# A change to a kernel

A Trainium2 kernel in raw Bass. Each change is traced through the code before it is run; then its result is given, and at the end why.

## The inputs

From the reference program:

~~~python
D_MODEL = 1024
BATCH = 1
SEQ = 256
DEPTH = 2
GRID_W = 64
CTX_LEN = 256
WIN_H = 8
WIN_W = 16
HD_A = 64
H_A = D_MODEL // 2 // HD_A
H_B = 4
DV_B = D_MODEL // 2 // H_B
DK_B = DV_B // 2
MLSTM_CHUNK = 64
HD_C = 128
H_C = D_MODEL // HD_C
KV_C = max(H_C // 4, 1)
Q_BLOCK = 128
ROPE_THETA = 10000.0
N_EXPERTS = 16
N_GROUPS = 4
EXP_PER_GROUP = N_EXPERTS // N_GROUPS
TOP_K = 2
D_FF_EXPERT = D_MODEL // 2
N_EVEN = (DEPTH + 1) // 2
N_ODD = DEPTH // 2
D_MIX = H_A * HD_A + H_B * DV_B
SIZES_EVEN = (H_A * HD_A, H_A * HD_A, H_A * HD_A,
              H_B * DK_B, H_B * DK_B, H_B * DV_B, H_B * DV_B, 4 * H_B)
D_IN_EVEN = sum(SIZES_EVEN)
SIZES_ODD = (H_C * HD_C, KV_C * HD_C, KV_C * HD_C)
D_IN_ODD = sum(SIZES_ODD)
EPS = 1e-6
NEG_BIG = -1e30
N_HEADS = 8
HEAD_DIM = 128
N_KV_HEADS = 2
ROPE_FRACTION_DIV = 4
ROPE_THETA_2 = 500000.0
IDX_HEADS = 8
IDX_DIM = 64
TOPK_MAX = 256
CONF_WIDTH = D_MODEL
CONF_KERNEL = 31
SC_WIDTH = D_MODEL
SC_KERNEL = 3
FFN_DIM = 2816
def setup_inputs(seed=0):
    out = dict(first_inputs(seed))
    for name, value in second_inputs(seed + 1).items():
        if name != "x":
            out[name + "_2"] = value
    return out
def setup_inputs(seed=0):
    import zlib
    import numpy as np
    out = dict(_drawn_inputs(seed))
    spreads = {}
    factors = {'na_q_norm_g': 8.0,
     'na_k_norm_g': 7.615,
     'na_rpb': 8.0,
     'gqa_q_norm_g': 5.25,
     'gqa_k_norm_g': 5.199,
     'q_norm_g_2': 5.98,
     'k_norm_g_2': 5.862,
     'conf_conv_b_2': 4.98,
     'conf_ln_b_2': 8.0,
     'ffn_conv_b_2': 4.958}
    for name, (base, spread) in spreads.items():
        noise = np.random.default_rng([zlib.crc32(name.encode()), seed]).standard_normal(out[name].shape)
        drawn = base * np.exp(spread * noise) if base else spread * noise
        out[name] = __import__('jax').numpy.asarray(drawn.astype(out[name].dtype))
    for name, factor in factors.items():
        out[name] = (out[name] * factor).astype(out[name].dtype)
    return out
~~~

## The kernel

This version passes the check below. Parts that the changes do not touch are left out, as marked.

~~~python
from contextlib import ExitStack
import numpy as np
import concourse.bass as bass
from concourse import mybir
F32 = mybir.dt.float32
BF16 = mybir.dt.bfloat16
ALU = mybir.AluOpType
ACT = mybir.ActivationFunctionType
AX = mybir.AxisListType.X
P = 128
D = 1024
KT = D // P
RING = 3
COLS = 512
EPS = 1e-6
BIG = 1e30
S_LAT = 256
S_CTX = 256
LT = S_LAT // P
CT = S_CTX // P
GRID_W = 64
ROWS = S_LAT // GRID_W
H_A, HD_A = 8, 64
H_B, DK_B, DV_B = 4, 64, 128
# ... lines 25 to 29 left out
N_EXP, N_GROUPS, EPG = 16, 4, 4
# ... lines 31 to 33 left out
CONF_K, SC_K = 31, 3
IDX_H, IDX_D = 8, 64
TOPK = 64
WIDTHS = [[128] * 4 + [96] * 5 + [64] * 7, [96] * 4 + [64] * 12]
FIXED = 3
# ... lines 39 to 44 left out
        self.sem = sem
        self.n = 0
def build(nc, A, out):
    ctx = ExitStack()
    serial = [0]
    def sb(stack, name, shape, dt=F32):
        serial[0] += 1
        return stack.enter_context(nc.sbuf_tensor(name, shape, dt))
    def signal(name):
        return Signal(ctx.enter_context(nc.semaphore(name)))
    bank = [ctx.enter_context(nc.psum_tensor(f"bank{i}", [P, COLS], F32)) for i in range(8)]
    ring = [sb(ctx, f"ring{i}", [P, KT * COLS]) for i in range(RING)]
    x = sb(ctx, "x", [P, 4, D])
    hT = sb(ctx, "hT", [P, KT, 512])
    ident = sb(ctx, "ident", [P, P])
    ones = sb(ctx, "ones", [P, P])
# ... lines 61 to 64 left out
    stage_done = signal("stage_done")
# ... lines 66 to 80 left out
    chunks = [0]
    block = ctx.enter_context(nc.Block())
# ... lines 83 to 90 left out
            def _(eng):
                if before:
                    eng.wait_ge(stage_done.sem, before)
                fn(eng)
                eng.drain()
                eng.sem_inc(stage_done.sem, 1)
# ... lines 97 to 104 left out
        def end(self):
            stage_done.n += self.members
    def chunk(n):
        return ring[n % RING]
    def stream(parts):
        n0 = chunks[0]
# ... lines 111 to 129 left out
    used_at = {}
# ... lines 131 to 152 left out
        for dst, src in pairs:
            eng.dma_start(dst, src).then_inc(sig.sem, 16)
            sig.n += 16
    st = Stage()
    @st.scalar
    def _(act):
        load(act, cond_landed, [(cond[:, :, :], A["cond"]), (fold[:, :], A["fold"])])
        load(act, x_landed, [(x[:, CT:CT + LT, :], A["x"][0].rearrange("(m p) d -> p m d", p=P)),
                             (x[:, 0:CT, :], A["ctx"][0].rearrange("(m p) d -> p m d", p=P))])
        load(act, mod_params_landed,
             [(gcols[:, :, 0, :], A["norm_mix_cols"].rearrange("l p k -> p l k")),
              (gcols[:, :, 1, :], A["norm_ffn_cols"].rearrange("l p k -> p l k")),
              (bcols[:, :, :], A["ada_b_cols"].rearrange("l p k -> p l k"))])
    @st.gpsimd
    def _(pool):
        pool.memset(silu_c[:, :, :], 0.0)
        pool.memset(ident[:, :], 0.0)
        pool.memset(ones[:, :], 1.0)
        pool.memset(eps_col[:, :], EPS)
        pool.drain()
        pool.affine_select(out=ident[:, :], in_=ident[:, :], compare_op=ALU.not_equal, fill=1.0,
                           base=0, pattern=[[-1, P]], channel_multiplier=1)
# ... lines 175 to 262 left out
            def _(sp):
                load(sp, params_landed,
                     [(router_w[:, :, :], A["router_w_wide"].rearrange("p (k n) -> p k n", k=KT)),
                      (router_b[:, :], A["router_b"].unsqueeze(0).to_broadcast([P, N_EXP])),
                      (na_gain[:, 0:1], A["na_q_gain"]), (na_gain[:, 1:2], A["na_k_gain"]), (na_window[:, :], A["window"]),
                      (ml_gb[:, :], A["mlstm_gate_b"].to_broadcast([P, 16])),
                      (g_gain[:, 0, :], A["gqa_q_norm_g"].to_broadcast([P, HD_C])),
                      (g_gain[:, 1, :], A["gqa_k_norm_g"].to_broadcast([P, HD_C])),
                      (g_rope[:, :, :, :], A["rope_grid"])])
# ... lines 272 to 341 left out
        nt = len(tiles)
# ... lines 343 to 351 left out
            def _(pe):
                for i in range(nt):
                    pe.wait_ge(rows_scaled.sem, r0 + i + 1)
                    for k in range(KT):
                        mm = pe.transpose(bank[2 * i + k // 4][:, (k % 4) * P:(k % 4 + 1) * P], xn[:, i, k * P:(k + 1) * P],
                                          ident[:, :])
                        if k % 4 == 3:
                            mm.then_inc(bank_full.sem, 1)
# ... lines 360 to 389 left out
    def moe(l, tiles, gateb, extra, extra_free):
        widths = WIDTHS[l]
        first_row = [sum(widths[:e]) for e in range(N_EXP)]
        nt = len(tiles)
        n_tok = nt * P
        h_rows = nc.dram_tensor(f"moe_h{l}", (n_tok, D), F32, kind="Internal").ap()
        y_rows = nc.dram_tensor(f"moe_y{l}", (sum(widths), D), F32, kind="Internal").ap()
        SA, SB = 64, 32
        def sem(name):
            return ctx.enter_context(nc.semaphore(f"{name}{l}"))
        with ExitStack() as mem:
# ... lines 401 to 416 left out
            h_stored = sem("h_stored")
# ... lines 418 to 434 left out
            def halves(j):
                b = buffers[j % N_BUF]
                which = order[j][0]
                return [b[:, h * 2048:(h + 1) * 2048].rearrange("p (k n) -> p k n", k=4 if which == "up" else 2)
                        for h in range(2)]
            def load_weights(sp, j, at):
                which, e, half = order[j]
                for h, dst in enumerate(halves(j)):
                    src = ((w1, w3)[h] if which == "up" else w2)[at].rearrange("o (t p) n -> p (o t) n", p=P)
                    src = src[:, 4 * half:4 * half + 4, :] if which == "up" else src[:, 2 * h:2 * h + 2, :]
                    sp.dma_start(dst, src).then_inc(w_landed[j % N_BUF], 16)
            @block.sync
            def _(sp):
                sp.wait_ge(stage_done.sem, extra_free)
                for j in range(N_BUF):
                    if j >= len(extra):
                        used, value = used_at[n0 + j - len(extra) - RING]
                        sp.wait_ge(used.sem, value)
                    load_weights(sp, j, slice(order[j][1], order[j][1] + 1))
# ... lines 454 to 464 left out
            picks_ready, idx_made, idx_ready = sem("picks_ready"), sem("idx_made"), sem("idx_ready")
            experts_ready = sem("experts_ready")
            hs_landed = [sem("hs_landed_even"), sem("hs_landed_odd")]
            hs_turned, hg_ready = sem("hs_turned"), sem("hg_ready")
            up_done, down_done = sem("up_done"), sem("down_done")
            wide_kept, rest_kept = sem("wide_kept"), sem("rest_kept")
            hidden_turned, silu_done, hidT_ready = sem("hidden_turned"), sem("silu_done"), sem("hidT_ready")
            ye_ready, dest_ready = sem("ye_ready"), sem("dest_ready")
# ... lines 473 to 485 left out
            def n_passes(eng):
                return eng.value_load(passes[0:1, 0:1], min_val=1, max_val=n_tok // SA)
# ... lines 488 to 499 left out
                    def freed(j):
                        which_was, e_was, half_was = order[(j - N_BUF) % n_w]
                        back = 0 if j >= N_BUF else 1
                        if which_was == "up":
                            sp.wait_ge(up_done, p * 32 + (2 * e_was + half_was + 4 - 32 * back))
                        else:
                            sp.wait_ge(down_done, p * parts[N_EXP] + (parts[e_was + 1] + 4 - parts[N_EXP] * back))
# ... lines 507 to 515 left out
            def _(pe):
                def landed(p, j):
                    pe.wait_ge(w_landed[j % N_BUF], p * (n_w // N_BUF * 32) + (j // N_BUF + 1) * 32)
                def rows_landed(p, e):
                    pe.wait_ge(hs_landed[e % 2], p * 128 + (e // 2 + 1) * 16)
# ... lines 521 to 565 left out
                def down(p, e):
# ... lines 567 to 610 left out
            def _(pool):
                pool.wait_ge(h_stored, 16 * nt)
                with pool.Fori(0, n_passes(pool)) as p:
                    pool.wait_ge(idx_ready, p + 1)
                    for e in range(N_EXP):
                        S = widths[e]
# ... lines 617 to 634 left out
            def _(act):
                def finish(p, e):
# ... lines 637 to 656 left out
                with act.Fori(0, n_passes(act)) as p:
                    for e in range(N_EXP + 1):
                        if e:
                            act.wait_ge(hidden_turned, p * N_EXP + (e + 1))
                            last = act.activation(sgT[:, 0:4 * SA].rearrange("p (k s) -> p k s", k=4),
                                                  bank[4][:, :].rearrange("p (k w s) -> p w k s", k=4, w=2)[:, 0],
                                                  ACT.Silu)
                            if rest[e - 1] == SA:
                                last = act.activation(sgT[:, 4 * SA:].rearrange("p (k s) -> p k s", k=4),
                                                      bank[5][:, :].rearrange("p (k w s) -> p w k s", k=4, w=2)[:, 0],
                                                      ACT.Silu)
                            elif rest[e - 1] == SB:
                                last = act.activation(
# ... lines 670 to 672 left out
                            last.then_inc(silu_done, 1)
                        if e < N_EXP:
                            act.wait_ge(up_done, p * 32 + (2 * e + 5))
                            act.wait_ge(hidden_turned, p * N_EXP + (e + 1))
                            act.activation(upped[:, 0:COLS], bank[2][:, :], ACT.Copy).then_inc(wide_kept, 1)
# ... lines 678 to 688 left out
            def _(dve):
                def take_rows(p, e):
                    dve.wait_ge(up_done, p * 32 + (2 * e + 1))
                    for half in range(2):
                        dve.wait_ge(hs_turned, p * 32 + (2 * e + half + 5))
                        dve.tensor_copy(hg[:, e % 2, 4 * half:4 * half + 4, 0:widths[e]],
                                        bank[half][:, 0:4 * widths[e]].rearrange("p (k s) -> p k s", k=4))\
                            .then_inc(hg_ready, 1)
                def take_rest(p, e):
                    dve.wait_ge(up_done, p * 32 + (2 * e + 5))
                    dve.wait_ge(hidden_turned, p * N_EXP + (e + 1))
                    dve.tensor_copy(upped[:, COLS:COLS + 8 * rest[e]], bank[3][:, 0:8 * rest[e]]).then_inc(rest_kept, 1)
                def multiply(p, e):
                    dve.wait_ge(silu_done, p * N_EXP + (e + 1))
                    dve.wait_ge(down_done, p * parts[N_EXP] + (parts[e] + 4))
                    last = dve.tensor_tensor(hidA[:, :, :], sgT[:, 0:4 * SA].rearrange("p (k s) -> p k s", k=4),
                                             bank[4][:, :].rearrange("p (k w s) -> p w k s", k=4, w=2)[:, 1], ALU.mult)
                    if rest[e] == SA:
                        last = dve.tensor_tensor(hidB[:, :].rearrange("p (k s) -> p k s", k=4),
                                                 sgT[:, 4 * SA:].rearrange("p (k s) -> p k s", k=4),
                                                 bank[5][:, :].rearrange("p (k w s) -> p w k s", k=4, w=2)[:, 1], ALU.mult)
                    elif rest[e] == SB:
                        last = dve.tensor_tensor(
# ... lines 712 to 714 left out
                    last.then_inc(hidT_ready, 1)
                def spread(table, n):
# ... lines 717 to 721 left out
                with dve.Fori(0, n_passes(dve)) as p:
# ... lines 723 to 726 left out
                    ins.then_inc(picks_ready, 1)
                    dve.wait_ge(idx_made, p + 1)
                    dve.tensor_copy(idx[:, :], bank[7][:, 0:N_EXP]).then_inc(idx_ready, 1)
# ... lines 730 to 735 left out
                    dve.tensor_reduce(expert[:, :], whose[:, :, :], AX, ALU.max).then_inc(experts_ready, 1)
                    spread(tables[:, 0, :], first)
                    spread(tables[:, 1, :], width)
                    dve.tensor_scalar(held[:, 0, :, :], rank[:, :, :], 0.0, None, ALU.is_ge)
                    dve.tensor_tensor(held[:, 1, :, :], rank[:, :, :], width[:, :, :], ALU.is_lt)
                    dve.tensor_scalar(wgt_now[:, :, :], width[:, :, :], -1.0, None, ALU.add)
                    dve.drain()
                    dve.tensor_tensor(wgt_now[:, :, :], rank[:, :, :], wgt_now[:, :, :], ALU.min)
# ... lines 744 to 749 left out
                    dve.tensor_tensor(wgt_now[:, :, :], wgt[:, :, :], held[:, 0, :, :], ALU.mult)
                    dve.tensor_tensor(rank[:, :, :], rank[:, :, :], width[:, :, :], ALU.subtract)
                    dve.drain()
                    take_rows(p, 0)
                    for e in range(N_EXP):
                        if e:
                            multiply(p, e - 1)
                        if e < N_EXP - 1:
                            take_rows(p, e + 1)
                        if rest[e]:
                            take_rest(p, e)
                    multiply(p, N_EXP - 1)
                    for i, m in enumerate(tiles):
                        dve.wait_ge(yg_landed[i], p * 32 + 32)
                        dve.wait_ge(yg_scaled, p * nt + (i + 1))
                        dve.scalar_tensor_tensor(yg(i, 0), yg(i, 1), wgt_now[:, i, 1:2], yg(i, 0),
                                                 ALU.mult, ALU.add)
                        dve.drain()
                        dve.tensor_tensor(yg(i, 0), yg(i, 0), gateb[:, 1, int(m < CT), :], ALU.mult)
                        dve.drain()
                        dve.tensor_tensor(x[:, m, :], yg(i, 0), x[:, m, :], ALU.add).then_inc(yg_added, 1)
            st.end()
            ring_free.n += 1
# ... lines 773 to 778 stand in the diff
        r0, g0 = route_made.n, route_picked.n
        n_tok = nt * P
        part = sb(mem, f"r_part{l}", [P, n_tok])
        warm = sb(mem, f"r_warm{l}", [P, 1])
        sc = sb(mem, f"r_sc{l}", [P, nt, N_EXP])
        sel = sb(mem, f"r_sel{l}", [P, nt, N_EXP])
        pair = sb(mem, f"r_pair{l}", [P, nt * N_GROUPS, 6])
        gs = sb(mem, f"r_gs{l}", [P, nt * N_GROUPS])
        best = sb(mem, f"r_best{l}", [P, nt])
        hots = sb(mem, f"r_hots{l}", [P, 2, nt, N_EXP])
        hot, hot2 = hots[:, 0], hots[:, 1]
        tie = sb(mem, f"r_tie{l}", [P, N_EXP])
        fuller = sb(mem, f"r_fuller{l}", [P, N_EXP, N_EXP])
        at = sb(mem, f"r_at{l}", [P, 2, nt])
        inverse = sb(mem, f"r_inverse{l}", [P, 3, N_EXP])
        prio = sb(mem, f"r_prio{l}", [P, N_EXP])
        before = sb(mem, f"r_before{l}", [P, P])
# ... lines 796 to 800 left out
        st = Stage()
        @st.gpsimd
        def _(pool):
            pool.iota(prio[:, :], pattern=[[-1, N_EXP]], base=N_EXP, channel_multiplier=0,
                      allow_small_or_imprecise_dtypes=True)
            pool.iota(iota[:, :], pattern=[[1, P]], base=0, channel_multiplier=0,
                      allow_small_or_imprecise_dtypes=True)
            pool.iota(tie[:, :], pattern=[[-1, N_EXP]], base=N_EXP, channel_multiplier=0,
                      allow_small_or_imprecise_dtypes=True)
            for w in dict.fromkeys(widths):
                a, n = widths.index(w), widths.count(w)
                pool.iota(tables[:, 0, a:a + n], pattern=[[w, n]], base=sum(widths[:a]), channel_multiplier=0,
                          allow_small_or_imprecise_dtypes=True)
# ... lines 814 to 817 left out
            pool.iota(token[:, :], pattern=[[P, nt]], base=0, channel_multiplier=1,
                      allow_small_or_imprecise_dtypes=True)
            pool.affine_select(out=before[:, :], in_=ones[:, :], compare_op=ALU.is_gt, fill=0.0,
                               base=0, pattern=[[1, P]], channel_multiplier=-1)
            pool.drain()
            pool.sem_inc(route_made.sem, 1)
        @st.tensor
        def _(pe):
# ... lines 826 to 847 left out
            pe.matmul(bank[7][:, 0:nt * N_EXP], ones[:, :], every, start=True, stop=True).then_inc(bank_full.sem, 1)
        @st.scalar
        def _(act):
            act.activation(warm[:, :], ones[:, 0:1], ACT.Sigmoid)
            act.wait_ge(bank_full.sem, f0 + LOGITS)
            act.activation(part[:, :], bank[0][:, 0:n_tok], ACT.Copy).then_inc(act_out.sem, 1)
# ... lines 854 to 856 left out
            for j in range(2 * nt):
# ... lines 858 to 860 left out
                if j % 2:
                    m = j // 2
                    act.wait_ge(bank_free_act.sem, b0 + j + 1)
                    act.dma_start(h_rows[m * P:(m + 1) * P, :], h_tok[:, m, :]).then_inc(h_stored, 16)
        @st.vector
        def _(dve):
# ... lines 867 to 891 left out
            hg = pair[:, :, 0].rearrange("p (m g) -> p m g", g=N_GROUPS)
# ... lines 893 to 971 left out
    def heads_and_attention(gates, early, wo_landed, extra):
        with ExitStack() as mem:
# ... lines 974 to 1004 left out
            def sig(name):
                return ctx.enter_context(nc.semaphore(f"e_{name}"))
# ... lines 1007 to 1056 left out
            def _(sp):
                sp.wait_ge(stage_done.sem, allocated)
                load(sp, bias_landed, loads)
# ... lines 1060 to 1067 left out
            def _(sp):
                sp.wait_ge(val_full, 8)
                sp.wait_ge(hm_ready, 1)
                load(sp, wo_landed, [(early[:, 0:KT * COLS].rearrange("p (k n) -> p k n", k=KT),
                                      rows(A["even_w_out"][0])[:, :, 0:COLS])])
# ... lines 1073 to 1083 left out
            DENSE, MAX, KEYS, VALS = bank[0:2], bank[2], bank[3:6], bank[6:8]
            S, T, O = bank[2:4], bank[4:6], bank[6]
# ... lines 1086 to 1420 left out
                def weigh(n, j):
                    h, r = runs[n]
                    q = 4 * n + j
                    cols = span(r, j)
                    dve.scalar_tensor_tensor(e_t[:, q % 2, cols], MAX[:, cols], colc[:, j, 0, r * 4 + h:r * 4 + h + 1],
                                             cap_of(r, j).rearrange("p b c -> p (b c)"), ALU.subtract, ALU.max)\
                        .then_inc(exp_in, 1)
# ... lines 1428 to 1602 left out
            def _(sp):
                sp.wait_ge(stage_done.sem, allocated)
                load(sp, wo_landed, [(wt[1], rows(A["even_w_out"][0])[:, :, COLS:2 * COLS])])
# ... lines 1606 to 1655 left out
    def odd_mixer(gates):
        with ExitStack() as mem:
# ... lines 1658 to 1670 left out
            def sig(name):
                return ctx.enter_context(nc.semaphore(f"g_{name}"))
# ... lines 1673 to 1698 left out
            DENSE, S, T, O = bank[0:2], bank[2:4], bank[4], bank[5]
# ... lines 1700 to 1969 left out
        before = stage_done.n
        def issue():
            @block.sync
            def _(sp):
                sp.wait_ge(stage_done.sem, before)
                load(sp, second_landed, loads)
        small["issue"] = issue
    def hybrid_layers(spare):
        PAD = 32
# ... lines 1979 to 1998 left out
        weighed = spare[:, 1, 0, :].rearrange("p (b n) -> p b n", b=2)
# ... lines 2000 to 2020 left out
        def sig(name):
            return ctx.enter_context(nc.semaphore(f"y_{name}"))
# ... lines 2023 to 2042 left out
        n0 = chunks[0]
# ... lines 2044 to 2057 left out
        parts = []
# ... lines 2059 to 2119 left out
        S, T, O = bank[4:6], bank[6], bank[7]
        st = Stage()
# ... lines 2122 to 2471 left out
        def _(dve):
# ... lines 2473 to 2536 left out
            def keep(l, s):
# ... lines 2538 to 2543 left out
                dst, pad = (glu, PAD) if kind == "a" else (cx, 2)
# ... lines 2545 to 2575 left out
            def tap(l, k):
# ... lines 2577 to 2579 left out
                for f in range(KT):
                    src = glu[:, f, PAD - (CONF_K - 1) + k:PAD - (CONF_K - 1) + k + S_LAT]
# ... lines 2582 to 2631 left out
            def merge(l, s):
# ... lines 2633 to 2636 left out
                for half in range(2):
                    f = 4 * c + 2 * half
                    b = bank[p + half][:, :].rearrange("p (f t) -> p f t", f=2)
                    dst = merged[:, f:f + 2, :] if kind == "at" else weighed[:, half, :].rearrange("p (f t) -> p f t", f=2)
# ... lines 2641 to 2649 left out
                else:
                    dve.sem_inc(freed_dve, 1)
            def up(l, c):
# ... lines 2653 to 2719 left out
        def _(pool):
# ... lines 2721 to 2723 left out
            pool.sem_inc(pads_zero, 1)
            for l in range(2):
                sw = small[l]["sw"]
                sem, value = freed_at(l, ("c", 3))
                pool.wait_ge(sem, value)
                sem, value = freed_at(l, ("cb", 1))
                pool.wait_ge(sem, value)
# ... lines 2731 to 2741 left out
                pool.sem_inc(short_done, 1)
        st.end()
        @block.sync
        def _(sp):
            for c in range(2):
                for i in range(LT):
                    sp.wait_ge(out_ready, or0 + 2 * c + i + 1)
                    sp.dma_start(out[0, i * P:(i + 1) * P, c * COLS:(c + 1) * COLS],
                                 x[:, CT + i, c * COLS:(c + 1) * COLS]).then_inc(out_landed, 16)
            sp.wait_ge(out_landed, ol0 + 64)
    def first_layer(l, gates, extra):
        extra_free = [stage_done.n]
        if l:
            modulated(modc[l], 0, list(range(4)))
            odd_mixer(gates)
        else:
# ... lines 2758 to 2764 stand in the diff
        begin()
        gates = [None, sb(ctx, "gateb1", [P, 2, 1, D])]
        with ExitStack() as mem:
            gates[0] = sb(mem, "gateb0", [P, 2, 2, D])
            first_layer(0, gates, chunk_buffers(mem, 0))
        load_second_block(ctx)
        with ExitStack() as mem:
            first_layer(1, gates, chunk_buffers(mem, 1))
        hybrid_layers(gates[1])
    program()
    ctx.close()
def constants():
# ... lines 2777 to 2795 left out
def layouts(i):
    a = {n: i[n] for n in ("x", "ctx", "ada_w", "ada_b", "even_w_in", "even_w_out", "na_rpb", "mlstm_gate_b",
                           "mlstm_norm_g", "odd_w_in", "odd_w_out", "gqa_q_norm_g", "gqa_k_norm_g",
                           "router_b", "exp_w1", "exp_w3", "exp_w2", "w_in_2", "q_norm_g_2", "k_norm_g_2",
                           "w_attn_out_2", "w_conf_out_2", "w_sc_out_2", "w_o_2", "w_up_2", "w_down_2")}
    def cols(v):
# ... lines 2802 to 2818 left out
def kernel(**inputs):
# ... lines 2820 to 2822 left out
    arrays, A = {}, {}
    for name, a in layouts({n: np.asarray(v) for n, v in inputs.items()}).items():
        arrays[f"in_{name}"] = a
        A[name] = nc.dram_tensor(f"in_{name}", a.shape, mybir.dt.from_np(a.dtype), kind="ExternalInput").ap()
# ... lines 2827 to 2830 left out
~~~

## The check

Each version is built for the chip and then run in the instruction-level simulator with its race detector on. The run must end, and the outputs must be finite and agree with the reference within bounds. A version can fail by a data race, a semaphore race, a deadlock, NaN or inf, wrong values, a read of memory that it has not written, or a refusal by the build. The simulator fills memory that was never written with NaN and refuses most reads of bytes that still belong to an earlier tile.

## Change 1, to the kernel above

~~~diff
--- before.py
+++ after.py
@@ -773,6 +773,406 @@
             chunks[0] += n_w
             for j in range(RING):
                 used_at[chunks[0] - RING + j] = (ring_free, 1)
+    def moe_summed(l, tiles, gateb, extra, extra_free):
+        widths = WIDTHS[l]
+        nt = len(tiles)
+        n_tok = nt * P
+        h_rows = nc.dram_tensor(f"moe_h{l}", (n_tok, D), F32, kind="Internal").ap()
+        SA, SB = 64, 32
+        def sem(name):
+            return ctx.enter_context(nc.semaphore(f"{name}{l}"))
+        with ExitStack() as mem:
+            rank = sb(mem, f"rank{l}", [P, nt, 2])
+            wgt = sb(mem, f"wgt{l}", [P, nt, 2])
+            width = sb(mem, f"width{l}", [P, nt, 2])
+            mine = sb(mem, f"mine{l}", [P, nt, 2, N_EXP])
+            placed = sb(mem, f"placed{l}", [P, nt * 2, N_EXP])
+            weighed = sb(mem, f"weighed{l}", [P, nt * 2, N_EXP])
+            place_of = sb(mem, f"place_of{l}", [P, N_EXP])
+            tables = sb(mem, f"tables{l}", [P, 2, N_EXP])
+            whose = sb(mem, f"whose{l}", [P, N_EXP, N_EXP])
+            expert = sb(mem, f"expert{l}", [P, N_EXP], mybir.dt.int32)
+            iota = sb(mem, f"iota{l}", [P, P])
+            passes = sb(mem, f"passes{l}", [P, 1], mybir.dt.int32)
+            h_stored = sem("h_stored")
+            h_tok = sb(mem, f"h_tok{l}", [P, nt, D])
+            n0 = chunks[0]
+            buffers = [b[:, :] for b in extra] + [chunk(n0 + r)[:, :] for r in range(RING)]
+            N_BUF = len(buffers)
+            w_landed = [sem(f"w_landed{r}_") for r in range(N_BUF)]
+            w1, w3, w2 = A["exp_w1"][l], A["exp_w3"][l], A["exp_w2"][l]
+            order = [("up", 0, 0), ("up", 0, 1)]
+            for e in range(1, N_EXP):
+                order += [("up", e, 0), ("up", e, 1), ("down", e - 1, 0)]
+            order.append(("down", N_EXP - 1, 0))
+            place = {what: j for j, what in enumerate(order)}
+            n_w = len(order)
+            def halves(j):
+                b = buffers[j % N_BUF]
+                which = order[j][0]
+                return [b[:, h * 2048:(h + 1) * 2048].rearrange("p (k n) -> p k n", k=4 if which == "up" else 2)
+                        for h in range(2)]
+            def load_weights(sp, j, at):
+                which, e, half = order[j]
+                for h, dst in enumerate(halves(j)):
+                    src = ((w1, w3)[h] if which == "up" else w2)[at].rearrange("o (t p) n -> p (o t) n", p=P)
+                    src = src[:, 4 * half:4 * half + 4, :] if which == "up" else src[:, 2 * h:2 * h + 2, :]
+                    sp.dma_start(dst, src).then_inc(w_landed[j % N_BUF], 16)
+            @block.sync
+            def _(sp):
+                sp.wait_ge(stage_done.sem, extra_free)
+                for j in range(N_BUF):
+                    if j >= len(extra):
+                        used, value = used_at[n0 + j - len(extra) - RING]
+                        sp.wait_ge(used.sem, value)
+                    load_weights(sp, j, slice(order[j][1], order[j][1] + 1))
+            route(l, mem, h_rows, h_stored, h_tok, rank, wgt, mine, placed, place_of, tables, iota, passes, nt, widths)
+            picks = sb(mem, f"picks{l}", [P, 2 * nt, P])
+            idx = sb(mem, f"idx{l}", [P, N_EXP], mybir.dt.int32)
+            step = sb(mem, f"step{l}", [P, N_EXP + 1])
+            hs = hT[:, 0:4, :].rearrange("p k t -> p (k t)").rearrange("p (b d) -> p b d", b=2)
+            hg = hT[:, 4:8, :].rearrange("p k t -> p (k t)").rearrange("p (b k s) -> p b k s", b=2, k=KT)
+            upped = sb(mem, f"upped{l}", [P, 2 * COLS])
+            sgT = sb(mem, f"sgT{l}", [P, 8 * SA])
+            hidA = sb(mem, f"hidA{l}", [P, 4, SA])
+            hidB = sb(mem, f"hidB{l}", [P, 4 * SA])
+            ye = sb(mem, f"ye{l}", [P, 2, 768])
+            lane = sb(mem, f"lane{l}", [P, 2, P])
+            lane_picks = sb(mem, f"lane_picks{l}", [P, 2, 2 * nt, P])
+            both = sb(mem, f"both{l}", [P, 2 * nt, 2, N_EXP])
+            slot_of = sb(mem, f"slot_of{l}", [P, 2, 2 * N_EXP])
+            token_no = sb(mem, f"token_no{l}", [P, n_tok])
+            spread = sb(mem, f"spread{l}", [P, 2, 2, n_tok])
+            gated = sb(mem, f"gated{l}", [P, 2, COLS])
+            picks_ready, idx_made, idx_ready = sem("picks_ready"), sem("idx_made"), sem("idx_ready")
+            experts_ready = sem("experts_ready")
+            hs_landed = [sem("hs_landed_even"), sem("hs_landed_odd")]
+            hs_turned, hg_ready = sem("hs_turned"), sem("hg_ready")
+            up_done, down_done = sem("up_done"), sem("down_done")
+            wide_kept, rest_kept = sem("wide_kept"), sem("rest_kept")
+            hidden_turned, silu_done, hidT_ready = sem("hidden_turned"), sem("silu_done"), sem("hidT_ready")
+            ye_ready, lanes_ready, slots_made, spread_ready = [sem(n) for n in (
+                "ye_ready", "lanes_ready", "slots_made", "spread_ready")]
+            summed, added, lane_made = sem("summed"), sem("added"), sem("lane_made")
+            ahead = {hs_turned: 4, hg_ready: 2, wide_kept: 1, rest_kept: 1, hidden_turned: 1, hidT_ready: 1,
+                     ye_ready: 2, up_done: 3, down_done: 4, summed: 4, added: 2}
+            routed = stage_done.n
+            rest = [w - SA for w in widths]
+            rests = [sum(r > 0 for r in rest[:e]) for e in range(N_EXP + 1)]
+            parts = [e + rests[e] for e in range(N_EXP + 1)]
+            def n_passes(eng):
+                return eng.value_load(passes[0:1, 0:1], min_val=1, max_val=n_tok // SA)
+            @block.sync
+            def _(sp):
+                sp.wait_ge(stage_done.sem, routed)
+                for s, n in ahead.items():
+                    sp.sem_inc(s, n)
+                sp.wait_ge(experts_ready, 1)
+                at = [slice(e, e + 1) for e in range(FIXED)]
+                at += [bass.ds(sp.value_load(expert[0:1, e:e + 1], min_val=0, max_val=N_EXP - 1), 1)
+                       for e in range(FIXED, N_EXP)]
+                with sp.Fori(0, n_passes(sp)) as p:
+                    def freed(j):
+                        which_was, e_was, half_was = order[(j - N_BUF) % n_w]
+                        back = 0 if j >= N_BUF else 1
+                        if which_was == "up":
+                            sp.wait_ge(up_done, p * 32 + (2 * e_was + half_was + 4 - 32 * back))
+                        else:
+                            sp.wait_ge(down_done, p * parts[N_EXP] + (parts[e_was + 1] + 4 - parts[N_EXP] * back))
+                    with sp.If_ne(sp.to_reg(p), 0):
+                        for j in range(N_BUF):
+                            freed(j)
+                            load_weights(sp, j, at[order[j][1]])
+                    for j in range(N_BUF, n_w):
+                        freed(j)
+                        load_weights(sp, j, at[order[j][1]])
+            st = Stage()
+            @st.tensor
+            def _(pe):
+                def landed(p, j):
+                    pe.wait_ge(w_landed[j % N_BUF], p * (n_w // N_BUF * 32) + (j // N_BUF + 1) * 32)
+                def rows_landed(p, e):
+                    pe.wait_ge(hs_landed[e % 2], p * 128 + (e // 2 + 1) * 16)
+                    pe.wait_ge(added, p * 2 * N_EXP + max(2 * e - 4, 2))
+                def turn_rows(p, e):
+                    S = widths[e]
+                    for half in range(2):
+                        if e == 0:
+                            pe.wait_ge(hg_ready, p * 32 + (half + 1))
+                        for k in range(4):
+                            kk = 4 * half + k
+                            mm = pe.transpose(bank[half][:, k * S:(k + 1) * S], hs[0:S, e % 2, kk * P:(kk + 1) * P],
+                                              ident[0:S, 0:S])
+                        mm.then_inc(hs_turned, 1)
+                def up(p, e, half):
+                    j = place["up", e, half]
+                    if half == 0:
+                        pe.wait_ge(hg_ready, p * 32 + (2 * e + 4))
+                        pe.wait_ge(wide_kept, p * N_EXP + (e + 1))
+                        pe.wait_ge(rest_kept, p * rests[N_EXP] + (rests[e] + 1))
+                    landed(p, j)
+                    w = halves(j)
+                    for k in range(4):
+                        kk = 4 * half + k
+                        for a in range(2):
+                            mm = pe.matmul(bank[2][SA * a:SA * a + SA, :], hg[:, e % 2, kk, 0:SA], w[a][:, k, :],
+                                           start=(kk == 0), stop=(kk == KT - 1))
+                    for k in range(4):
+                        kk = 4 * half + k
+                        if rest[e] == SA:
+                            for a in range(2):
+                                mm = pe.matmul(bank[3][SA * a:SA * a + SA, :], hg[:, e % 2, kk, SA:2 * SA], w[a][:, k, :],
+                                               start=(kk == 0), stop=(kk == KT - 1))
+                        elif rest[e] == SB:
+                            for q in range(4):
+                                mm = pe.matmul(bank[3][SB * q:SB * q + SB, 0:256], hg[:, e % 2, kk, SA:SA + SB],
+                                               w[q // 2][:, k, 256 * (q % 2):256 * (q % 2) + 256],
+                                               start=(kk == 0), stop=(kk == KT - 1))
+                    mm.then_inc(up_done, 1)
+                def turn_hidden(p, e):
+                    pe.wait_ge(wide_kept, p * N_EXP + (e + 2))
+                    pe.wait_ge(rest_kept, p * rests[N_EXP] + (rests[e + 1] + 1))
+                    pe.wait_ge(hidT_ready, p * N_EXP + (e + 1))
+                    for k in range(4):
+                        mm = pe.transpose(bank[4][:, k * P:(k + 1) * P], upped[:, k * P:(k + 1) * P], ident[:, :])
+                    for j in range(rest[e] // 16):
+                        mm = pe.transpose(bank[5][:, j * P:(j + 1) * P], upped[:, COLS + j * P:COLS + (j + 1) * P],
+                                          ident[:, :])
+                    mm.then_inc(hidden_turned, 1)
+                def down(p, e):
+                    j = place["down", e, 0]
+                    pe.wait_ge(hidT_ready, p * N_EXP + (e + 2))
+                    landed(p, j)
+                    w = halves(j)
+                    pe.wait_ge(ye_ready, p * parts[N_EXP] + (parts[e] + 2))
+                    for k in range(4):
+                        for a in range(2):
+                            mm = pe.matmul(bank[6][SA * a:SA * a + SA, :], hidA[:, k, :],
+                                           w[k // 2][:, k % 2, COLS * a:COLS * a + COLS], start=(k == 0), stop=(k == 3))
+                    mm.then_inc(down_done, 1)
+                    for k in range(4):
+                        if rest[e] == SA:
+                            for a in range(2):
+                                mm = pe.matmul(bank[7][SA * a:SA * a + SA, :], hidB[:, k * SA:(k + 1) * SA],
+                                               w[k // 2][:, k % 2, COLS * a:COLS * a + COLS],
+                                               start=(k == 0), stop=(k == 3))
+                        elif rest[e] == SB:
+                            for q in range(4):
+                                mm = pe.matmul(bank[7][SB * q:SB * q + SB, 0:256], hidB[:, k * SB:(k + 1) * SB],
+                                               w[k // 2][:, k % 2, 256 * q:256 * q + 256], start=(k == 0), stop=(k == 3))
+                    if rest[e]:
+                        mm.then_inc(down_done, 1)
+                def sum_up(p, e, i):
+                    if i == 0:
+                        pe.wait_ge(spread_ready, p * N_EXP + (e + 1))
+                        pe.wait_ge(ye_ready, p * parts[N_EXP] + (parts[e + 1] + 2))
+                    pe.wait_ge(hg_ready, p * 32 + (2 * min(e + 3, N_EXP - 1) + 4))
+                    pe.wait_ge(added, p * 2 * N_EXP + (2 * e + i + 2))
+                    t = slice(i * P, (i + 1) * P)
+                    for a in range(2):
+                        mm = pe.matmul(bank[a][:, :], spread[SA * a:SA * a + SA, e % 2, 0, t],
+                                       ye[SA * a:SA * a + SA, e % 2, 0:COLS], start=True, stop=(rest[e] == 0))
+                    if rest[e]:
+                        for q in range(4):
+                            mm = pe.matmul(bank[q // 2][:, 256 * (q % 2):256 * (q % 2) + 256],
+                                           spread[SB * q:SB * q + SB, e % 2, 1, t], ye[SB * q:SB * q + SB, e % 2, COLS:],
+                                           start=False, stop=(q % 2 == 1))
+                    mm.then_inc(summed, 1)
+                with pe.Fori(0, n_passes(pe)) as p:
+                    pe.wait_ge(picks_ready, p + 1)
+                    for i in range(2 * nt):
+                        mm = pe.matmul(bank[7][:, 0:N_EXP], picks[:, i, :], mine[:, i // 2, i % 2, :],
+                                       start=(i == 0), stop=(i == 2 * nt - 1))
+                    mm.then_inc(idx_made, 1)
+                    pe.wait_ge(lanes_ready, p + 1)
+                    for b in range(2):
+                        for i in range(2 * nt):
+                            mm = pe.matmul(bank[6][:, 32 * b:32 * b + 32], lane_picks[:, b, i, :],
+                                           both[:, i, :, :].rearrange("p a e -> p (a e)"), start=(i == 0),
+                                           stop=(i == 2 * nt - 1))
+                    mm.then_inc(slots_made, 1)
+                    rows_landed(p, 0)
+                    turn_rows(p, 0)
+                    for e in range(N_EXP):
+                        up(p, e, 0)
+                        if e < N_EXP - 1:
+                            rows_landed(p, e + 1)
+                        if e:
+                            turn_hidden(p, e - 1)
+                        if e < N_EXP - 1:
+                            turn_rows(p, e + 1)
+                        up(p, e, 1)
+                        if e >= 2:
+                            sum_up(p, e - 2, 0)
+                        if e:
+                            down(p, e - 1)
+                        if e >= 2:
+                            sum_up(p, e - 2, 1)
+                    turn_hidden(p, N_EXP - 1)
+                    sum_up(p, N_EXP - 2, 0)
+                    down(p, N_EXP - 1)
+                    sum_up(p, N_EXP - 2, 1)
+                    for i in range(nt):
+                        sum_up(p, N_EXP - 1, i)
+            @st.gpsimd
+            def _(pool):
+                for a in range(2):
+                    pool.iota(lane[:, 0, SA * a:SA * a + SA], pattern=[[1, SA]], base=0, channel_multiplier=0,
+                              allow_small_or_imprecise_dtypes=True)
+                for q in range(4):
+                    pool.iota(lane[:, 1, SB * q:SB * q + SB], pattern=[[1, SB]], base=SA, channel_multiplier=0,
+                              allow_small_or_imprecise_dtypes=True)
+                pool.iota(token_no[:, :], pattern=[[1, n_tok]], base=0, channel_multiplier=0,
+                          allow_small_or_imprecise_dtypes=True)
+                pool.drain()
+                pool.sem_inc(lane_made, 1)
+                pool.wait_ge(h_stored, 16 * nt)
+                with pool.Fori(0, n_passes(pool)) as p:
+                    pool.wait_ge(idx_ready, p + 1)
+                    for e in range(N_EXP):
+                        S = widths[e]
+                        pool.wait_ge(hs_turned, p * 32 + (2 * e + 2))
+                        pool.tensor_tensor(step[:, e:e + 1], ones[:, 0:1], ones[:, 0:1], ALU.mult)
+                        pool.indirect_dma_start(hs[0:S, e % 2, :], None, h_rows[:, :],
+                                                bass.IndirectOffsetOnAxis(idx[0:S, e:e + 1], 0))\
+                            .then_inc(hs_landed[e % 2], 16)
+                    pool.drain()
+            @st.scalar
+            def _(act):
+                def finish(p, e):
+                    act.wait_ge(summed, p * 2 * N_EXP + (2 * e + 2))
+                    act.wait_ge(down_done, p * parts[N_EXP] + (parts[e] + 5))
+                    act.activation(ye[:, e % 2, 0:COLS], bank[6][:, :], ACT.Copy).then_inc(ye_ready, 1)
+                    if rest[e]:
+                        act.wait_ge(down_done, p * parts[N_EXP] + (parts[e] + 6))
+                        act.activation(ye[:, e % 2, COLS:COLS + 8 * rest[e]], bank[7][:, 0:8 * rest[e]], ACT.Copy)\
+                            .then_inc(ye_ready, 1)
+                with act.Fori(0, n_passes(act)) as p:
+                    for e in range(N_EXP + 1):
+                        if e:
+                            act.wait_ge(hidden_turned, p * N_EXP + (e + 1))
+                            last = act.activation(sgT[:, 0:4 * SA].rearrange("p (k s) -> p k s", k=4),
+                                                  bank[4][:, :].rearrange("p (k w s) -> p w k s", k=4, w=2)[:, 0],
+                                                  ACT.Silu)
+                            if rest[e - 1] == SA:
+                                last = act.activation(sgT[:, 4 * SA:].rearrange("p (k s) -> p k s", k=4),
+                                                      bank[5][:, :].rearrange("p (k w s) -> p w k s", k=4, w=2)[:, 0],
+                                                      ACT.Silu)
+                            elif rest[e - 1] == SB:
+                                last = act.activation(
+                                    sgT[:, 4 * SA:4 * SA + 4 * SB].rearrange("p (j h s) -> p j h s", j=2, h=2),
+                                    bank[5][:, 0:256].rearrange("p (j w h s) -> p w j h s", j=2, w=2, h=2)[:, 0],
+                                    ACT.Silu)
+                            last.then_inc(silu_done, 1)
+                        if e < N_EXP:
+                            act.wait_ge(up_done, p * 32 + (2 * e + 5))
+                            act.wait_ge(hidden_turned, p * N_EXP + (e + 1))
+                            act.activation(upped[:, 0:COLS], bank[2][:, :], ACT.Copy).then_inc(wide_kept, 1)
+                        if e:
+                            finish(p, e - 1)
+            @st.vector
+            def _(dve):
+                def take_rows(p, e):
+                    dve.wait_ge(up_done, p * 32 + (2 * e + 1))
+                    for half in range(2):
+                        dve.wait_ge(hs_turned, p * 32 + (2 * e + half + 5))
+                        dve.tensor_copy(hg[:, e % 2, 4 * half:4 * half + 4, 0:widths[e]],
+                                        bank[half][:, 0:4 * widths[e]].rearrange("p (k s) -> p k s", k=4))\
+                            .then_inc(hg_ready, 1)
+                def take_rest(p, e):
+                    dve.wait_ge(up_done, p * 32 + (2 * e + 5))
+                    dve.wait_ge(hidden_turned, p * N_EXP + (e + 1))
+                    dve.tensor_copy(upped[:, COLS:COLS + 8 * rest[e]], bank[3][:, 0:8 * rest[e]]).then_inc(rest_kept, 1)
+                def multiply(p, e):
+                    dve.wait_ge(silu_done, p * N_EXP + (e + 1))
+                    dve.wait_ge(down_done, p * parts[N_EXP] + (parts[e] + 4))
+                    last = dve.tensor_tensor(hidA[:, :, :], sgT[:, 0:4 * SA].rearrange("p (k s) -> p k s", k=4),
+                                             bank[4][:, :].rearrange("p (k w s) -> p w k s", k=4, w=2)[:, 1], ALU.mult)
+                    if rest[e] == SA:
+                        last = dve.tensor_tensor(hidB[:, :].rearrange("p (k s) -> p k s", k=4),
+                                                 sgT[:, 4 * SA:].rearrange("p (k s) -> p k s", k=4),
+                                                 bank[5][:, :].rearrange("p (k w s) -> p w k s", k=4, w=2)[:, 1], ALU.mult)
+                    elif rest[e] == SB:
+                        last = dve.tensor_tensor(
+                            hidB[:, 0:4 * SB].rearrange("p (h j s) -> p j h s", h=2, j=2),
+                            sgT[:, 4 * SA:4 * SA + 4 * SB].rearrange("p (j h s) -> p j h s", j=2, h=2),
+                            bank[5][:, 0:256].rearrange("p (j w h s) -> p w j h s", j=2, w=2, h=2)[:, 1], ALU.mult)
+                    last.then_inc(hidT_ready, 1)
+                def weigh(p, e):
+                    dve.wait_ge(summed, p * 2 * N_EXP + (2 * e + 2))
+                    for b in range(1 + (rest[e] > 0)):
+                        ins = dve.tensor_scalar(spread[:, e % 2, b, :], token_no[:, :], slot_of[:, b, e:e + 1],
+                                                slot_of[:, b, N_EXP + e:N_EXP + e + 1], ALU.is_equal, ALU.mult)
+                    ins.then_inc(spread_ready, 1)
+                def add_sums(p, e, i):
+                    dve.wait_ge(summed, p * 2 * N_EXP + (2 * e + i + 5))
+                    m = tiles[i]
+                    for a in range(2):
+                        cols = slice(a * COLS, (a + 1) * COLS)
+                        ins = dve.tensor_tensor(gated[:, a, :], bank[a][:, :], gateb[:, 1, int(m < CT), cols], ALU.mult)
+                    ins.then_inc(added, 1)
+                    dve.drain()
+                    for a in range(2):
+                        cols = slice(a * COLS, (a + 1) * COLS)
+                        dve.tensor_tensor(x[:, m, cols], gated[:, a, :], x[:, m, cols], ALU.add)
+                    dve.drain()
+                with dve.Fori(0, n_passes(dve)) as p:
+                    dve.drain()
+                    for i in range(2 * nt):
+                        ins = dve.tensor_scalar(picks[:, i, :], iota[:, :], rank[:, i // 2, i % 2:i % 2 + 1],
+                                                None, ALU.is_equal)
+                    ins.then_inc(picks_ready, 1)
+                    dve.wait_ge(idx_made, p + 1)
+                    dve.tensor_copy(idx[:, :], bank[7][:, 0:N_EXP]).then_inc(idx_ready, 1)
+                    dve.tensor_tensor(whose[:, :, :], place_of[:, :].unsqueeze(1).to_broadcast([P, N_EXP, N_EXP]),
+                                      iota[:, 0:N_EXP].unsqueeze(2).to_broadcast([P, N_EXP, N_EXP]), ALU.is_equal)
+                    dve.drain()
+                    dve.tensor_tensor(whose[:, :, :], whose[:, :, :],
+                                      iota[:, 0:N_EXP].unsqueeze(1).to_broadcast([P, N_EXP, N_EXP]), ALU.mult)
+                    dve.drain()
+                    dve.tensor_reduce(expert[:, :], whose[:, :, :], AX, ALU.max).then_inc(experts_ready, 1)
+                    dve.wait_ge(lane_made, 1)
+                    for b in range(2):
+                        for i in range(2 * nt):
+                            dve.tensor_scalar(lane_picks[:, b, i, :], lane[:, b, :], rank[:, i // 2, i % 2:i % 2 + 1], None,
+                                              ALU.is_equal)
+                    dve.tensor_copy(both[:, :, 0, :], mine[:, :, :, :].rearrange("p m c e -> p (m c) e"))
+                    dve.tensor_tensor(both[:, :, 1, :], placed[:, :, :],
+                                      wgt[:, :, :].rearrange("p m c -> p (m c)").unsqueeze(2)
+                                      .to_broadcast([P, 2 * nt, N_EXP]), ALU.mult).then_inc(lanes_ready, 1)
+                    dve.tensor_tensor(weighed[:, :, :], placed[:, :, :],
+                                      tables[:, 1, :].unsqueeze(1).to_broadcast([P, 2 * nt, N_EXP]), ALU.mult)
+                    dve.drain()
+                    dve.tensor_reduce(width[:, :, :].rearrange("p m c -> p (m c)"), weighed[:, :, :], AX, ALU.add)
+                    dve.drain()
+                    dve.tensor_tensor(rank[:, :, :], rank[:, :, :], width[:, :, :], ALU.subtract)
+                    dve.drain()
+                    dve.wait_ge(slots_made, p + 1)
+                    dve.tensor_copy(slot_of[:, :, :], bank[6][:, 0:64].rearrange("p (b e) -> p b e", b=2))
+                    dve.drain()
+                    take_rows(p, 0)
+                    for e in range(N_EXP):
+                        if e:
+                            multiply(p, e - 1)
+                        if e < N_EXP - 1:
+                            take_rows(p, e + 1)
+                        if rest[e]:
+                            take_rest(p, e)
+                        if e:
+                            weigh(p, e - 1)
+                        if e >= 2:
+                            add_sums(p, e - 2, 0)
+                            add_sums(p, e - 2, 1)
+                    multiply(p, N_EXP - 1)
+                    add_sums(p, N_EXP - 2, 0)
+                    add_sums(p, N_EXP - 2, 1)
+                    weigh(p, N_EXP - 1)
+                    for i in range(nt):
+                        add_sums(p, N_EXP - 1, i)
+            st.end()
+            chunks[0] += n_w
+            for j in range(RING):
+                used_at[chunks[0] - RING + j] = (stage_done, stage_done.n)
     MAX_PASSES = 8
     def route(l, mem, h_rows, h_stored, h_tok, rank, wgt, mine, placed, place_of, tables, iota, passes, nt, widths):
         f0, a0, b0 = bank_full.n, act_out.n, bank_free_act.n
@@ -2758,7 +3158,7 @@
             even_mixer(gates, extra, extra_free)
         tiles = list(range(4)) if l == 0 else [2, 3]
         modulated(modc[l], 1, tiles)
-        moe(l, tiles, gates[l], extra, extra_free[0])
+        (moe, moe_summed)[l](l, tiles, gates[l], extra, extra_free[0])
     def chunk_buffers(mem, l):
         return [sb(mem, f"extra{l}_{i}", [P, KT * COLS]) for i in range(EXTRA)]
     def program():
~~~

### Trace

1. The hunks, in order.
 - Hunk 1, set-up: adds `moe_summed` with new tiles `lane`, `lane_picks`, `both`, `slot_of`, `token_no`, `spread`, `gated`, and a two-slot `ye`. It reloads weights through `order` and `place`.
 - Hunk 1, semaphores: `lanes_ready`, `slots_made`, `spread_ready`, `summed`, `added`, `lane_made`, with initial credits in `ahead`.
 - Hunk 1, PE: slot matmuls into bank 6, and `sum_up` into banks 0 and 1, which also hold `turn_rows`. ACT `finish` writes `ye`; DVE has `weigh` and `add_sums`.
 - Hunk 1, tail: `used_at` becomes `(stage_done, stage_done.n)`.
 - Hunk 2: layer 1 calls `moe_summed`, layer 0 keeps `moe`.

2. Shapes for l=1. `tiles` is [2, 3], so nt=2 and n_tok=256. Widths are four 96 and twelve 64; `rest` is four 32 then zeros; `rests[16]`=4 and `parts[16]`=20. `ye` has 768 columns, and `COLS + 8 * 32` is 768, so it fits exactly. `gateb1` is [P,2,1,D] and `int(m < CT)` is 0 for m=2,3, in range.

3. Does `slot_of` name the right token? `mine` feeds `idx`, which indexes `h_rows`, so it carries token numbers. `lane[:, 0]` is 0..63 twice and `lane[:, 1]` is 64..95 four times. Bank 6 holds a wide row at partition 64a+s with model columns 512a; bank 7 holds rest rows at 32q+s with columns 256q. `spread` on partition 64a+s is weight where token_no equals the token, which matches `ye[SA * a:...]` to `bank[a]`. For q=3 the output is bank 1, columns 256 to 511, that is model column 768, as in `w[..., 256 * q:]`. An empty slot has token 0 and weight 0, so it contributes 0, and its gathered row is token 0, finite. Ranks outside this pass meet no lane of the expert. Values agree.

4. Are the new bytes written before the first read? GpSimd iotas, drain, `sem_inc(lane_made, 1)`; DVE waits `lane_made` before `lane_picks`, and `token_no` is read later on DVE. `both` and `lane_picks` precede `lanes_ready`. `slot_of` is copied after `slots_made`, then drained. `spread[:, :, 1]` is written only if `rest[e]`, and read only then. All closed. `rank` is subtracted only after `lane_picks` reads it, and a drain stands between writer and next reader.

5. Banks 0 and 1 are shared. At PE trip e the order is `up(e,0)`, `turn_rows(e+1)`, `up(e,1)`, `sum_up(e-2,0)`, `down(e-1)`, `sum_up(e-2,1)`.
 - Does a sum overwrite unread transposes? `sum_up(e-2)` waits `hg_ready` at 2(e+1)+4=2e+6; credit 2 plus takes 0..e+1, 2(e+2), is 2e+6. Exact. For the last sums `min` gives 34 = 2+32.
 - Does a transpose overwrite an unread sum? Before `turn_rows(e)`, `rows_landed` waits `added` at 2e-4. With credit 2 that is 2(e-3) sums, experts 0..e-4. The sums issued before trip e-1 are exactly 0..e-4. At e=4 it needs 4: both sums of expert 0. At e=15 it needs 26: sums 0..11. Next pass, e=0: 32p+2, all sums.
 - Sum on sum: `added` at 2e+i+2 means every earlier sum was read. DVE increments `added` on its last PSUM read, and `gated` is followed by a drain.

6. Could the new waits form a cycle? A middle trip, e=5.
 - PE `sum_up(3,0)` needs `spread_ready` 4, `weigh(3)` in DVE trip 4; `ye_ready` `parts[4]`+2=10, `finish(3)` from ACT trip 4, after `down(3)` in PE trip 4; and `hg_ready` 16, `take_rows(6)` in DVE trip 5, before that trip's `add_sums(3,0)`.
 - `take_rows(6)` needs `up_done` 13, that is 10 ups, 0..4, and the turns of row 6, which PE issues before `sum_up(3,0)`. DVE `multiply(4)` ahead of it needs the silu of ACT trip 5, from `turn_hidden(4)`, issued before `turn_rows(6)`.
 - `down(4)` needs `hidT_ready` 6, `multiply(4)` done. `add_sums(3,1)` waits 2*3+1+5=12, credit 4 plus 8 sums.
 - `weigh(4)` waits `summed` 10, six sums, experts 0..2, issued by PE trip 4. It releases `spread` slot 0 from expert 2. Every edge points backwards.

7. The tail. `turn_hidden(15)` needs `hidT_ready` 16, which is `multiply(14)`. `sum_up(14,0)` needs `weigh(14)` and `added` 30, 28 sums, experts 0..13, added in DVE trip 15. DVE then runs `multiply(15)`, which PE has fed. `finish(15)` waits `summed` 32, 28 sums, and `down(15)`. `sum_up(15,i)` needs `weigh(15)`, `ye_ready` 22 and the earlier `added`. DVE issues `add_sums(14,1)` before `weigh(15)`, and PE issues `sum_up(14,1)` first. No cycle.

8. `ye` reuse: `finish(e)` waits `summed` 2e+2, with credit 4 all sums through e-2, the last readers of slot e%2. Bank 6: `down(e)` waits `ye_ready` `parts[e]`+2, all earlier finishes. The slot matmuls of the next pass follow `sum_up(15)`, which waited for `finish(15)`. Bank 6 is copied to `slot_of` before `multiply(0)`, on which `down(0)` waits. Closed.

9. Credits: could a PE increment meet a wait meant for the SP credit? `weigh(0)` waits `summed` 2, and no sum can run before `weigh(0)`. `added` starts at 2, and DVE adds only after a sum that waited for 2. `ye_ready` 2 similarly precedes `finish(0)`. Each wait is met by one history.

10. Accumulation flags. For e<4, `start=True` covers the whole of bank a, then q pairs use `start=False` on halves. The Trainium skill's PSUM page says a matmul without the flag adds where the bit is set; the first matmul set all 512 columns. In bank 6, group b=1 starts only after b=0 stopped, in other columns, so clearing bits costs nothing.

11. Row tiles in one bank: is it a collision? q=0 reads partitions 0..31 and q=1 partitions 32..63, both into bank 0, after a 64-row matmul. The PSUM page warns that different row tiles of TensorE may not access one bank at the same time, and the TensorE page says small row tiles run concurrently. Nothing stands between q=0 and q=1. This is a real hazard on silicon for experts 0..3. In the printed lines both are one queue's matmuls, and the TensorE page has them starting and completing in program order. Whether the simulator models the overlap is not printed. The suspicion stays open but is not certain to be reported. Start partitions 0, 32, 64, 96 are legal.

12. Operand legality: `add_sums` reads one PSUM and one SBUF input; `weigh` has two fp32 pointer scalars; GpSimd touches no PSUM. The iotas are SBUF writes. All legal.

13. Weight ring: `freed` uses `up_done` 2e+half+4 with credit 3, and `down_done` `parts[e+1]`+4 with credit 4, so each reload follows its reader. `used_at` now points at `stage_done` after `st.end()`, reached only when the stage's engines have drained, so later loads wait for PE's last weight read.

14. Space: layer 1 holds 256 tokens, and the largest new tiles, `lane_picks`, `spread` and `gated`, are 4 KiB each. The total cannot be formed, as declarations at lines 131 to 152 are left out.

15. Weighing. Every counted wait closes. The riskiest new access is `sum_up` on banks 0 and 1, closed by the `hg_ready` and `added` waits. The residual risks are the row tiles sharing a bank (B) and the unseen space total (H). The forecast is a pass.

Verdict before the run: it passes the check (chance of passing: 69 in 100).

### Result

The version failed with a data race.

~~~text
PsumBankConflict: PSUM bank conflict (core 0): PE WRITE(bank0) and the earlier PE WRITE(bank0) both use PSUM bank 0, partitions 0-31, and nothing orders them: the earlier instruction is PE instruction #2711 and engine PE is only synchronized with PE instructions through #2684. PSUM collision: two Tensor Engine matmuls from different row tiles (stationary operands at SBUF partitions 0 and 32, tiling mode 32x128) write the same PSUM bank quadrant (partitions 0-127 and 0-127) without ordering. The PE array runs different row tiles of one tiling mode concurrently; on trn2 this is NRT error 1004 (PSUM_COLLISION) at 4 or more fp32 columns per matmul and silently wrong sums at 1-2 columns.
Prior Instruction I-8297 :  PE Matmult out=[dt.float32@bank0_set:[[512, 128], [1, 256]]] in=[dt.float32@ye1_set+512:[[1536, 32], [1, 256]], dt.float32@spread1_set+256:[[1024, 32], [1, 128]]] start_tensor_calc=False stop_tensor_calc=False tile_size=(32, 128) tile_position=(0, 0) 
Current Instruction I-8298 :  PE Matmult out=[dt.float32@bank0_set+256:[[512, 128], [1, 256]]] in=[dt.float32@ye1_set+49664:[[1536, 32], [1, 256]], dt.float32@spread1_set+33024:[[1024, 32], [1, 128]]] start_tensor_calc=False stop_tensor_calc=True tile_size=(32, 128) tile_position=(32, 0) 
~~~

## Trying a fix

Step 11 found this fault: its q=0 and q=1 are I-8297 and I-8298, row tiles 0 and 32 of mode 32x128, both in bank 0. The pair q=2, q=3 repeats it in bank 1. Each second tile needs a semaphore wait for its bank's first.

~~~diff
--- before.py
+++ after.py
@@ -855,4 +855,5 @@
                 "ye_ready", "lanes_ready", "slots_made", "spread_ready")]
             summed, added, lane_made = sem("summed"), sem("added"), sem("lane_made")
+            quads_summed = sem("quads_summed")
             ahead = {hs_turned: 4, hg_ready: 2, wide_kept: 1, rest_kept: 1, hidden_turned: 1, hidT_ready: 1,
                      ye_ready: 2, up_done: 3, down_done: 4, summed: 4, added: 2}
@@ -974,5 +975,8 @@
                                        ye[SA * a:SA * a + SA, e % 2, 0:COLS], start=True, stop=(rest[e] == 0))
                     if rest[e]:
-                        for q in range(4):
+                        for q in (0, 2, 1, 3):
+                            if q == 1:
+                                mm.then_inc(quads_summed, 1)
+                                pe.wait_ge(quads_summed, p * (nt * rests[N_EXP]) + (nt * rests[e] + i + 1))
                             mm = pe.matmul(bank[q // 2][:, 256 * (q % 2):256 * (q % 2) + 256],
                                            spread[SB * q:SB * q + SB, e % 2, 1, t], ye[SB * q:SB * q + SB, e % 2, COLS:],
~~~

The matmul for q=2 completes after q=0, so its increment orders both before q=1 and q=3. Experts 0 to 3 give counts 1 to 8 per pass, matching nt * rests[16] = 8. Between sums, `added` orders the banks. One more semaphore is taken, and the total in use is not printed. The first sum stopped the run, so a later fault may still be hidden; a pass is likelier than not. Chance of passing: 77 in 100.

The patched version passed the check.

The run confirms that the missing order between row tiles was the fault, and the check reported no second one; the patched version was not run on a chip. The patch cures it: q=1 and q=3 start after q=0 and q=2 have completed. It also orders q=2 before q=1 and q=0 before q=3, pairs in different banks whose overlap was harmless; q=0 with q=2, and q=1 with q=3, may still overlap. Both hunks are needed together, and the printed lines show no other place to mend.

## Why change 1 failed

The rule is in the PSUM and TensorE pages of the Trainium skill: row tiles run concurrently, and two from one tiling mode must not write one bank and quadrant at the same time, even in different columns. Before the change, layer 1 ran `moe`, where the vector engine added the gathered rows, so `sum_up` did not exist. A chip would be harmed: these matmuls write 256 columns, and error 1004 comes from 4 columns up.

The trace in hindsight. Step 11 reached the exact pair and quoted the warning, then let it go: "the TensorE page has them starting and completing in program order". Program order of start and completion does not keep the writes of two overlapping matmuls apart. The same page has row tiles overlapping in flight, and the PSUM page reports the error as measured.

"Whether the simulator models the overlap is not printed" was then treated as doubt, although the check runs a race detector and the rule is a stated hardware error. The loop itself shows `bank[q // 2]` beside `SB * q` with no wait between. Step 11 also left out the second pair, q=2 and q=3 in bank 1.

Step 15 ranked this hazard as residual. Its claim that `sum_up` on banks 0 and 1 is "closed by the `hg_ready` and `added` waits" is false: those waits order a sum against the vector engine's reads, and neither stands between two matmuls of one sum. Its other residual, space, did not come about: the patched version keeps the same tiles and passes. The counts in steps 5 to 8 hold on recount.

To carry over. When a change splits a contraction into 32-row or 64-row matmuls, list each one's row tile, bank and quadrants. Where two different row tiles of one tiling mode write one bank and quadrant, look for a wait or an explicit drain between them that the first one's completion must precede, directly or through another engine; queue order and disjoint columns are not enough.
